# A change to a kernel

A Trainium2 kernel in Tile. Each change is traced through the code before it is run; then its result is given, and at the end why.

## The inputs

From the reference program:

~~~python
D_MODEL = 2048
BATCH = 1
SEQ = 256
DEPTH = 1
CHUNK = 64
N_MIXERS = 2
EPS = 1e-6
GLA_HEADS = 4
GLA_KEY_WIDTH = D_MODEL // 2
GLA_VAL_WIDTH = D_MODEL
GLA_DK = GLA_KEY_WIDTH // GLA_HEADS
GLA_DV = GLA_VAL_WIDTH // GLA_HEADS
GLA_GATE_RANK = 16
GLA_GATE_TEMP = 16.0
GLA_IN_WIDTH = 2 * GLA_KEY_WIDTH + 2 * GLA_VAL_WIDTH + GLA_GATE_RANK
S5_WIDTH = D_MODEL // 2
S5_GROUP = 16
S5_GROUPS = S5_WIDTH // S5_GROUP
S5_STATE = 64
S5_DT_MIN = 1e-3
S5_DT_MAX = 1e-1
S5_EIG_CLIP = -1e-4
MLP_HIDDEN = 4 * D_MODEL
N_HEADS = 8
HEAD_DIM = 128
ATTN_W = N_HEADS * HEAD_DIM
MOBA_BLOCK = 256
MOBA_TOPK = 3
MOBA_QCHUNK = 64
N_BUCKETS = 32
MAX_DISTANCE = 128
LRU_W = D_MODEL // 2
LRU_BLOCKS = 8
LRU_BW = LRU_W // LRU_BLOCKS
LRU_CONV = 4
LRU_C = 8.0
SC_W = D_MODEL // 2
SC_CONV = 3
D_FF = 4 * D_MODEL
N_BRANCH = 3
IN_SPLITS = (ATTN_W, ATTN_W, ATTN_W, LRU_W, LRU_W, SC_W, SC_W, SC_W, N_BRANCH * D_MODEL)
N_IN = sum(IN_SPLITS)
_drawn_inputs = setup_inputs
def setup_inputs(seed=0):
    out = dict(first_inputs(seed))
    for name, value in second_inputs(seed + 1).items():
        if name != "x":
            out[name + "_2"] = value
    return out
def setup_inputs(seed=0):
    import zlib
    import numpy as np
    out = dict(_drawn_inputs(seed))
    spreads = {}
    factors = {'gla_o_norm': 5.062,
     'mlp_norm': 2.989,
     'norm_mix_g_2': 2.793,
     'gate_b_2': 8.0,
     'rel_table_2': 6.578,
     'lru_ba_2': 64.0,
     'lru_bx_2': 28.693,
     'norm_mlp_g_2': 11.793,
     'final_g_2': 7.798,
     'lru_conv_b_2': 7.747}
    for name, (base, spread) in spreads.items():
        noise = np.random.default_rng([zlib.crc32(name.encode()), seed]).standard_normal(out[name].shape)
        drawn = base * np.exp(spread * noise) if base else spread * noise
        out[name] = __import__('jax').numpy.asarray(drawn.astype(out[name].dtype))
    for name, factor in factors.items():
        out[name] = (out[name] * factor).astype(out[name].dtype)
    return out
~~~

## The kernel

This version passes the check below. Parts that the changes do not touch are left out, as marked.

~~~python
import math
from contextlib import ExitStack
import numpy as np
import concourse.bass as bass
from concourse import mybir
from concourse.masks import make_identity
F32 = mybir.dt.float32
F32R = mybir.dt.float32r
AF = mybir.ActivationFunctionType
ALU = mybir.AluOpType
AX = mybir.AxisListType
D = 2048
S = 256
KB = 512
EPS = 1e-6
LOOK = 3
RAW = 3
BUDGET = 1
WARM = 8
NSLOT = 26
class Job:
    def __init__(self, w, kts, act, ev, key, need=None, pre=None, swap=False):
        self.w, self.kts, self.act, self.ev, self.key, self.swap = w, kts, act, ev, key, swap
        self.need = need or (lambda kt: ())
        self.pre = pre
def two_blocks(tc, A, out):
    nc = tc.nc
    es = ExitStack()
    with es:
        cp = es.enter_context(tc.tile_pool(name="cp", bufs=1))
        rawp = es.enter_context(tc.tile_pool(name="rawp", bufs=RAW))
        whp = es.enter_context(tc.tile_pool(name="whp", bufs=LOOK + 1))
        slp = es.enter_context(tc.tile_pool(name="slp", bufs=NSLOT))
        t2p = es.enter_context(tc.tile_pool(name="t2p", bufs=5))
        t1p = es.enter_context(tc.tile_pool(name="t1p", bufs=6))
        smp = es.enter_context(tc.tile_pool(name="smp", bufs=24))
        ps = es.enter_context(tc.tile_pool(name="ps", bufs=2, space=bass.MemoryType.PSUM))
        dr = es.enter_context(tc.tile_pool(name="dr", bufs=1, space=bass.MemoryType.DRAM))
        es.enter_context(tc.manual_schedule())
        V, ACT, PE, POOL = nc.vector, nc.scalar, nc.tensor, nc.gpsimd
        def slot(shape, dt=F32, name="s"):
            return slp.tile(shape, dt, name=name, tag="s")
        def t2(name="t2", shape=(128, 512)):
            return t2p.tile(list(shape), F32, name=name, tag="t2")
        def t1(name="t1"):
            return t1p.tile([128, 256], F32, name=name, tag="t1")
        def sm(n, name="sm"):
            return smp.tile([128, n], F32, name=name, tag="sm")
        def tpt(shape, name="tp"):
            return ps.tile(shape, F32, name=name, tag="tp", bufs=2)
        def flat(ap):
            return ap.rearrange("p a b -> p (a b)")
        active, gens = [], {}
        def start(key, gen):
            rec = [gen, None, False]
            gens[key] = rec
            active.append(rec)
            return rec
        def advance(rec):
            try:
                rec[1] = next(rec[0]) or 0
            except StopIteration:
                rec[2] = True
                active.remove(rec)
        def done(key):
            return key in gens and gens[key][2]
        def tick():
            ready = []
            for rec in list(active):
                w = rec[1]
                if w is None:
                    advance(rec)
                elif isinstance(w, tuple):
                    if done(w):
                        ready.append(rec)
                elif w > 0:
                    rec[1] -= 1
                else:
                    ready.append(rec)
            for rec in ready[:BUDGET if len(active) < 5 else BUDGET + 1]:
                advance(rec)
        def drain(key):
            rec = gens[key]
            while not rec[2]:
                if isinstance(rec[1], tuple):
                    drain(rec[1])
                advance(rec)
        xres = cp.tile([128, 2, D], F32, name="xres")
        cst = cp.tile([128, 128], F32, name="cst")
        ident = cst
        cols = cp.tile([128, 164], F32, name="cols")
        colA, colB = cols[:, 0:48], cols[:, 48:164]
        ones = cp.tile([128, 128], F32, name="ones")
        chm = cp.tile([128, 256], F32, name="chm")
        Dch = cp.tile([128, 8, 4], F32, name="Dch")
        hb2 = cp.tile([128, 16], F32, name="hb2")
        sp2 = cp.tile([128, 8], F32, name="sp2")
        offB = {n: sum(k for _, k in VEC_B[:i]) for i, (n, _) in enumerate(VEC_B)}
        def bc(n, kt):
            o = offB[n] + kt
            return colB[:, o:o + 1]
        jobs = []
        chunks, halves = [], []
        st = {"dma": 0, "split": 0, "hold": False}
        raws, whs = {}, {}
        def plan():
            for j in jobs:
                first = len(halves)
                for g in range(0, len(j.kts), 4):
                    ks = j.kts[g:g + 4]
                    ci = len(chunks)
                    chunks.append((j, ks))
                    for h in range(0, 4, 2):
                        halves.append([j, ci, h, ks[h:h + 2], False, False])
                halves[first][4] = True
                halves[-1][5] = True
        def dma_chunk(pieces=1, between=None):
# ... lines 118 to 122 left out
            raw = rawp.tile([128, 4, KB], F32, name="raw")
# ... lines 124 to 131 left out
        def split_half(hooks=(None, None)):
# ... lines 133 to 140 left out
            wh = whp.tile([128, 2, KB], F32R, name="wh")
            wl = whp.tile([128, 2, KB], F32R, name="wl")
# ... lines 143 to 156 left out
        def mm(o, l, r, a, b):
            PE.matmul(o, l, r, start=a, stop=b)
        def swapped(s, acc, x, wh, wl, first, last):
            def long(n, i):
                mm(acc[n], wh[:, i, n * 128:(n + 1) * 128], flat(x[i]), first and i == 0, last and i == 1)
            def short(n, i):
                mm(acc[n][:, 0:256], wl[:, i, n * 128:(n + 1) * 128], x[i][:, 0, :], False, False)
# ... lines 164 to 172 left out
        def products(s, j, acc, x, wh, wl, first, last, toks=(0, 1)):
            if j.swap:
                swapped(s, acc, x, wh, wl, first, last)
            else:
                for i in range(2):
                    a, b = first and i == 0, last and i == 1
                    for t in toks:
                        xh = x[i][:, 0, t * 128:(t + 1) * 128]
                        xl = x[i][:, 1, t * 128:(t + 1) * 128]
                        mm(acc[t], xh, wh[:, i], a, False)
                        mm(acc[t], xh, wl[:, i], False, False)
                        mm(acc[t], xl, wh[:, i], False, b)
        def run():
            acc = None
            for s in range(len(halves)):
# ... lines 188 to 191 left out
                if is_first:
                    if j.pre:
                        j.pre()
                    acc = [ps.tile([128, KB], F32, name="acc", tag="acc", bufs=6) for _ in range(4 if j.swap else 2)]
# ... lines 196 to 198 left out
                if s == len(halves) - 4:
                    for t in range(2):
                        j.ev.early(t)
                        for q in range(s, s + 4):
# ... lines 203 to 208 left out
                            for h in range(2):
                                c = slice(h * 256, (h + 1) * 256)
                                o = ps.tile([128, KB], F32, name="acc", tag="acc", bufs=6)[:, c]
# ... lines 212 to 222 left out
        def pair_transpose(src, pr, name="tp"):
            tp = tpt([128, 2, 256], name)
            for i in range(2):
                for t in range(2):
                    PE.transpose(tp[:, i, t * 128:(t + 1) * 128], src(t, 2 * pr + i), ident)
            return tp
        def act_tile(name):
            return slot([128, 2, 2, 256], F32R, name)
        def split_pair(dst, src, mul=None):
            h, l = dst[:, :, 0, :], dst[:, :, 1, :]
            if mul is None:
                ACT.activation(h, src, AF.Copy)
                V.tensor_tensor(l, src, h.bitcast(F32), op=ALU.subtract)
            else:
                ACT.activation(h, src, AF.Copy, scale=mul)
                V.scalar_tensor_tensor(l, src, mul, h.bitcast(F32), op0=ALU.mult, op1=ALU.subtract)
        def split_cols(dst, src, cols):
            for i in range(2):
                split_one(dst, src, i, cols[i])
        def split_one(dst, src, i, col):
            h, l = dst[:, i, 0, :], dst[:, i, 1, :]
            ACT.activation(h, src[:, i, :], AF.Copy, scale=col)
            V.scalar_tensor_tensor(l, src[:, i, :], col, h.bitcast(F32), op0=ALU.mult, op1=ALU.subtract)
        def split_any(d, src, pr, cols, mul):
            if cols is None:
                split_pair(d, src, mul)
            else:
                split_cols(d, src, cols[2 * pr:2 * pr + 2])
        def g_turn(full, name, b, cols, mul, rest=1):
            blk = t2p.tile([128, 2, 4, 4, 32], F32, name="blk", tag="blk", bufs=1)
            for t in range(2):
                V.transpose(blk[:, t].rearrange("p f q c -> p (f q c)"), full(t))
            turned = slot([128, 4, 256], F32, "turned")
            to = turned.rearrange("p f (t q c) -> p f t q c", t=2, q=4)
            fr = blk.rearrange("p t f q c -> p f t q c")
            for a in range(4):
                yield 0
                for z in range(4):
                    o, i = to[32 * z:32 * z + 32, :, :, a, :], fr[32 * a:32 * a + 32, :, :, z, :]
                    if z % 2:
                        ACT.activation(o, i, AF.Copy)
                    else:
                        V.tensor_copy(o, i)
            for pr in range(2):
                if rest or not pr:
                    yield 0
                d = T[name, 2 * b + pr] = act_tile("a")
                split_any(d, turned[:, 2 * pr:2 * pr + 2, :], pr, cols, mul)
        def g_split(full, name, b, cols=None, mul=None):
            if b < (2 if name == "o1" else 3):
                yield from g_turn(full, name, b, cols, mul)
                return
            def src(t, i):
                return full(t)[:, i * 128:(i + 1) * 128]
            tps = [pair_transpose(src, 0)]
            yield 0
            tps.append(pair_transpose(src, 1))
            for pr in range(2):
                d = T[name, 2 * b + pr] = act_tile("a")
                split_any(d, tps[pr], pr, cols, mul)
                if pr == 0:
                    yield 0
        def g_sum(acc, dst):
            for n in range(4):
                r = t1("right")
                ACT.activation(r, acc[n][:, 256:512], AF.Copy)
                V.tensor_tensor(dst[:, n, :], acc[n][:, 0:256], r, op=ALU.add)
        def over4(ap):
            return ap[:, None, :].to_broadcast([128, 4, 256])
        def g_bcast(dst, cols):
            dgs = []
            for t in range(2):
                dg = t1("diag")[:, 0:128]
                V.tensor_scalar(dg, ident, cols[:, t:t + 1], None, op0=ALU.mult)
                dgs.append(dg)
            yield 1
            tp = tpt([128, 256], "rb")
            for t in range(2):
                mm(tp[:, t * 128:(t + 1) * 128], ones, dgs[t], True, True)
            yield 0
            V.tensor_copy(dst, tp)
        def rsqrt(dst, ss, n, tag):
            w = dst.shape[1]
            v = sm(w, "v" + tag)
            V.tensor_scalar(v, ss, 1.0 / n, EPS, op0=ALU.mult, op1=ALU.add)
            sq = sm(w, "sq" + tag)
            ACT.activation(sq, v, AF.Sqrt)
            y = sm(w, "y" + tag)
            V.reciprocal(y, sq)
            z = sm(w, "z" + tag)
            V.tensor_tensor(z, y, y, op=ALU.mult)
            V.tensor_tensor(z, z, v, op=ALU.mult)
            V.tensor_scalar(z, z, -0.5, 1.5, op0=ALU.mult, op1=ALU.add)
            V.tensor_tensor(dst, y, z, op=ALU.mult)
        def xblk(t, b):
            return xres[:, t, b * KB:(b + 1) * KB]
        def xsub(t, b, i):
            return xres[:, t, b * KB + i * 128:b * KB + (i + 1) * 128]
        def sumsq(ss, t, b):
            junk = t2("junk")
            ACT.activation(junk, xblk(t, b), AF.Square, accum_out=ss[:, t, b:b + 1])
        def total(dst, ss):
            V.tensor_reduce(dst, ss, axis=AX.X, op=ALU.add)
        T = {}
        def keep(name, n):
            T[name] = cp.tile([128, n], F32, name=name)
            return T[name]
        def stats(name):
            T[name] = cp.tile([128, 2, 4], F32, name=name)
            return T[name]
        w_in = A["gla_w_in"][0]
        xd = A["x"][0].rearrange("(t p) d -> p t d", p=128)
        xtd = A["x_t"].rearrange("(k p) s -> p k s", p=128)
        def load_x(b):
            nc.sync.dma_start(xres[:, :, b * KB:(b + 1) * KB], xd[:, :, b * KB:(b + 1) * KB])
        def load_xt(b, k0=0, k1=4, q=nc.sync):
            if b < 2 and k0 == 0:
                T["xt", b] = slot([128, 4, 256], F32, "xt")
            elif b >= 2:
                T["xt", b] = T["xt", b - 2]
            q.dma_start(T["xt", b][:, k0:k1, :], xtd[:, 4 * b + k0:4 * b + k1, :])
        def prep_xt(b):
            for pr in range(2):
                d = T["x1", 2 * b + pr] = act_tile("a")
                for i in range(2):
                    split_one(d, T["xt", b][:, 2 * pr:2 * pr + 2, :], i, colA[:, 4 * b + 2 * pr + i:4 * b + 2 * pr + i + 1])
                    yield 0
        def prep_x(name, b, cols):
            yield from g_split(lambda t: xblk(t, b), name, b, cols=cols)
        def acts(name):
            return lambda k: T[name, k // 2][:, k % 2]
        def x_need(name):
            return lambda k: ((name, k // 4),) if k >= 4 else ()
        rs1 = keep("rs1", 2)
        rs1h = keep("rs1h", 2)
        R1 = keep("R1", 256)
        R1q = keep("R1q", 256)
        def g_rs1():
            yield 6
            ss = stats("ss1")
            for b in range(5):
                if b < 4:
# ... lines 365 to 373 left out
            V.tensor_scalar(rs1h, rs1, 0.5, None, op0=ALU.mult)
            yield from g_bcast(R1, rs1)
            V.tensor_scalar(R1q, R1, 1.0 / 16.0, None, op0=ALU.mult)
        def ev_q(hf):
            def f(acc):
                q = T["qT", hf] = slot([128, 4, 256], F32, "qT")
                g_sum(acc, q)
                yield ("rs1",)
                V.tensor_tensor(q, q, over4(R1q), op=ALU.mult)
            return f
        def pre_glow():
            wgl = T["wgl"] = t1p.tile([128, 16, 16], F32, name="wgl", tag="t1")
            wgu = T["wgu"] = slot([96, 1024], F32, "wgu")
            nc.sync.dma_start(wgl, w_in[:, 6144:6160].rearrange("(k p) n -> p k n", p=128))
            for i in range(6):
                nc.sync.dma_start(wgu[16 * i:16 * i + 16, :], A["gla_w_gate_up"][0])
            start(("glow",), g_glow())
        def g_glow():
            wgl, wgu = T["wgl"], T["wgu"]
            wgp = [slot([128, 8, 128], F32R, "wgp") for _ in range(2)]
            for i in range(2):
                V.memset(wgp[i].bitcast(F32), 0.0)
            yield 0
            for i in range(2):
                h = wgp[i][:, :, 0:16]
                ACT.activation(h, wgl[:, 8 * i:8 * i + 8, :], AF.Copy)
                V.tensor_tensor(wgp[i][:, :, 16:32], wgl[:, 8 * i:8 * i + 8, :], h.bitcast(F32), op=ALU.subtract)
                for r in (32, 64):
                    ACT.activation(wgp[i][:, :, r:r + 32], wgp[i][:, :, 0:32].bitcast(F32), AF.Copy)
            yield 0
            wgr = slot([96, 1024], F32R, "wgr")
# ... lines 405 to 418 left out
            E = T["E"] = [slot([128, 4, 256], F32, "E") for _ in range(2)]
            U = [slot([128, 4, 256], F32, "U") for _ in range(2)]
# ... lines 421 to 449 left out
            for hf in range(2):
                e4 = E[hf].rearrange("p k (c s) -> p (k c) s", s=64)
                ACT.activation(Dch[:, 4 * hf:4 * hf + 4, :].rearrange("p k c -> p (k c)"), e4[:, :, 63], AF.Exp, scale=1.0 / 16.0)
                u4 = U[hf].rearrange("p k (c s) -> p (k c) s", s=64)
                V.tensor_tensor(u4, e4, e4[:, :, 63:64].to_broadcast([128, 16, 64]), op=ALU.subtract)
                yield 0
                ACT.activation(flat(E[hf]), flat(U[hf]), AF.Exp, scale=-1.0 / 16.0)
                yield 0
            for hf in range(2):
                V.tensor_tensor(E[hf], E[hf], over4(R1), op=ALU.mult)
                yield 0
        def ev_k(hf):
            def f(acc):
                k = T["kT", hf] = slot([128, 4, 256], F32, "kT")
                g_sum(acc, k)
                yield ("glow",)
                V.tensor_tensor(k, k, T["E"][hf], op=ALU.mult)
            return f
        def ev_v(h):
            def f(acc):
                T["v", h] = slot([128, 2, KB], F32, "v")
                ACT.activation(T["v", h][:, 0, :], acc[0], AF.Copy, scale=rs1[:, 0:1])
                V.tensor_scalar(T["v", h][:, 1, :], acc[1], rs1[:, 1:2], None, op0=ALU.mult)
                start(("head", h), g_head(h))
                yield 0
            return f
        def g_head(h):
# ... lines 477 to 481 left out
            P = t2("P", (128, 384))
            POOL.memset(P[64:128, 0:64], 0.0)
            POOL.memset(P[64:128, 256:320], 0.0)
            sc = tpt([128, KB], "sc")
            for c in (3, 2, 1, 0):
                r0 = 64 * (c % 2)
# ... lines 488 to 519 left out
        def ev_r(h):
            def f(acc):
                drain(("head", h))
                oh, cc = T["oh", h], T[f"cc{h}"]
                gt = []
                for t in range(2):
                    th = t2("th")
                    ACT.activation(th, acc[t], AF.Tanh, scale=rs1h[:, t:t + 1])
                    V.scalar_tensor_tensor(oh[:, t, :], th, 1.0, oh[:, t, :], op0=ALU.add, op1=ALU.mult)
                    V.scalar_tensor_tensor(oh[:, t, :], acc[t], cc[:, t:t + 1], oh[:, t, :], op0=ALU.mult, op1=ALU.mult)
                yield 1
                yield from g_split(lambda t: oh[:, t, :], "o1", h,
                                   cols=[bc("o_norm", i) for i in range(4)])
            return f
        def norm_tail(ss, n, name, cols):
            for t in range(2):
                sumsq(ss, t, n)
            yield 0
            yield from prep_x(name, n, cols)
        def finish_norm(key, ss, names):
            def g():
                tot = sm(2, "tot")
                total(tot, ss)
                rsqrt(names[0], tot, D, "n")
                V.tensor_tensor(names[1], names[0], names[0], op=ALU.mult)
                yield 0
            start(key, g())
        def ev_out1(n):
            def f(acc):
                for t in range(2):
                    V.tensor_tensor(xblk(t, n), acc[t], xblk(t, n), op=ALU.add)
                yield 0
                yield from norm_tail(T["ss2"], n, "x2", [bc("mlp_norm", 4 * n + i) for i in range(4)])
                if n == 3:
                    finish_norm("rs2", T["ss2"], (T["rs2"], T["rs2q"]))
            return f
        def job(w, c0, nk, act, ev, key, need=None, pre=None, swap=False):
            jobs.append(Job(w[:, c0:c0 + KB], list(range(nk)), act, ev, key, need, pre, swap))
        X1 = acts("x1")
        nx1 = x_need("x1")
        job(w_in, 0, 16, X1, ev_q(0), ("q", 0), nx1, swap=True)
        job(w_in, KB, 16, X1, ev_q(1), ("q", 1), pre=pre_glow, swap=True)
        for hf in range(2):
            job(w_in, 1024 + hf * KB, 16, X1, ev_k(hf), ("k", hf), swap=True)
        for h in range(4):
            job(w_in, 2048 + h * KB, 16, X1, ev_v(h), ("v", h))
        for h in range(4):
            job(w_in, 4096 + h * KB, 16, X1, ev_r(h), ("r", h))
        for n in range(4):
            job(A["gla_w_out"][0], n * KB, 16, acts("o1"), ev_out1(n), ("out1", n), lambda k: (("r", k // 4),))
        stats("ss2"), keep("rs2", 2), keep("rs2q", 2)
        def mlp(tag, w_up, w_down, xname, xkeys, rskey, rsq, ev_last):
            for hf in range(2):
                for jn in range(8):
                    def ev(acc, hf=hf, jn=jn):
                        ys = []
                        for t in range(2):
                            y = t2("up")
                            ACT.activation(y, acc[t], AF.Relu)
                            V.tensor_tensor(y, y, acc[t], op=ALU.mult)
                            ys.append(y)
                        yield 0
                        yield from g_turn(lambda t: ys[t], (tag, hf), jn, None, None, 0)
                    job(w_up, hf * 4096 + jn * KB, 16, acts(xname), ev, (tag + "up", hf, jn),
                        (lambda k: ((xkeys, k // 4),)) if hf == 0 and jn == 0 else None)
                for n in range(4):
                    def lhs(k, hf=hf):
                        return T[(tag, hf), k // 2][:, k % 2]
                    if hf == 0:
                        def ev(acc, n=n):
                            drain(rskey)
                            for t in range(2):
                                V.scalar_tensor_tensor(xblk(t, n), acc[t], rsq[:, t:t + 1], xblk(t, n), op0=ALU.mult, op1=ALU.add)
                            yield 0
                    else:
                        ev = ev_last(n)
                    job(w_down[hf * 4096:(hf + 1) * 4096, :], n * KB, 32, lhs, ev, (tag + "dn", hf, n),
                        (lambda k, hf=hf: ((tag + "up", hf, k // 4),)) if n == 0 else None,
                        pre=pre_dn.get((tag, hf, n)))
        def bcast(dst, ap, n):
            POOL.dma_start(dst, bass.AP(tensor=ap.tensor, offset=ap.offset, ap=[[0, 128], [1, n]]))
        pre_dn = {}
        def pre_fn():
            T["fn"] = [slot([128, 1024], F32, "fn") for _ in range(2)]
            for i in range(2):
                bcast(T["fn"][i], A["final_norm"][i * 1024:(i + 1) * 1024], 1024)
        pre_dn["m1", 1, 0] = pre_fn
        stats("ss3"), stats("ss4"), keep("r1", 2), keep("r12", 2), keep("R12s", 256)
        T["R12"], T["R12q"] = R1, R1q
        def g_r12():
            tot, tot2, r2 = sm(2, "tot3"), sm(2, "tot4"), sm(2, "r2")
            r1 = T["r1"]
            total(tot, T["ss3"])
            total(tot2, T["ss4"])
            rsqrt(r1, tot, D, "r1")
            V.tensor_tensor(tot2, tot2, r1, op=ALU.mult)
            V.tensor_tensor(tot2, tot2, r1, op=ALU.mult)
            rsqrt(r2, tot2, D, "r2")
            V.tensor_tensor(T["r12"], r1, r2, op=ALU.mult)
            yield from g_bcast(T["R12"], T["r12"])
            V.tensor_scalar(T["R12q"], T["R12"], float(128 ** -0.5), None, op0=ALU.mult)
            V.tensor_tensor(T["R12s"], T["R12"], T["R12"], op=ALU.mult)
            yield 0
        def ev_last1(n):
            def f(acc):
                for t in range(2):
                    V.scalar_tensor_tensor(xblk(t, n), acc[t], T["rs2q"][:, t:t + 1], xblk(t, n), op0=ALU.mult, op1=ALU.add)
                for t in range(2):
                    sumsq(T["ss3"], t, n)
                    V.tensor_tensor(xblk(t, n), xblk(t, n), T["fn"][n // 2][:, (n % 2) * KB:(n % 2 + 1) * KB], op=ALU.mult)
                yield 0
                yield from norm_tail(T["ss4"], n, "x3", [bc("norm_mix", 4 * n + i) for i in range(4)])
                if n == 3:
                    start(("r12",), g_r12())
            return f
        mlp("m1", A["mlp_w_up"][0], A["mlp_w_down"][0], "x2", "out1", "rs2", T["rs2q"], ev_last1)
        w2 = A["w_in_2"][0]
        X3 = acts("x3")
        r12 = T["r12"]
        def scol(j, kt):
            o = 16 + 8 * j + kt
            return colA[:, o:o + 1]
        def rows_scaled(acc, name, dst=None):
            drain(("r12",))
            d = dst if dst is not None else slot([128, 2, KB], F32, name)
            for t in range(2):
                ACT.activation(d[:, t, :], acc[t], AF.Copy, scale=r12[:, t:t + 1])
            return d
        def ev_cols(name, scale):
            def f(acc):
                d = slot([128, 4, 256], F32, "col")
                T[name] = d
                g_sum(acc, d)
                yield ("r12",)
                if scale:
                    V.tensor_tensor(d, d, over4(T[scale]), op=ALU.mult)
            return f
        def ev_sx(b):
            def f(acc):
                bs, cx = T["sb", b], T["sc", b]
                xs = slot([128, 4, 256], F32, "xs")
                g_sum(acc, xs)
                yield ("sc", b)
                yield ("sb", b)
                V.tensor_tensor(flat(cx), flat(cx), flat(xs), op=ALU.mult)
                yield 0
                for c in range(4):
                    kt = 4 * b + c
                    y, u = xs[:, c, :], cx[:, c, :]
                    V.tensor_scalar(y, u, scol(2, kt), None, op0=ALU.mult)
                    V.scalar_tensor_tensor(y[:, 1:], u[:, 0:255], scol(1, kt), y[:, 1:], op0=ALU.mult, op1=ALU.add)
                    V.scalar_tensor_tensor(y[:, 2:], u[:, 0:254], scol(0, kt), y[:, 2:], op0=ALU.mult, op1=ALU.add)
                    V.tensor_tensor(y, y, bs[:, c, :], op=ALU.mult)
                    yield 0
                for p in range(2):
                    d = T["yc", 2 * b + p] = act_tile("yc")
                    ACT.activation(d[:, :, 0, :], xs[:, 2 * p:2 * p + 2, :], AF.Copy)
                yield 0
                for p in range(2):
                    d = T["yc", 2 * b + p]
                    V.tensor_tensor(d[:, :, 1, :], xs[:, 2 * p:2 * p + 2, :], d[:, :, 0, :].bitcast(F32), op=ALU.subtract)
            return f
        def pre_lru():
            T["wa"] = slot([128, 8, 128], F32, "wa")
            T["wx"] = slot([128, 8, 128], F32, "wx")
            POOL.dma_start(T["wa"], A["lru_wa_2"][0].rearrange("g i j -> i g j"))
            POOL.dma_start(T["wx"], A["lru_wx_2"][0].rearrange("g i j -> i g j"))
        def g_lruconst():
            V.tensor_scalar(hb2[:, 0:8], colB[:, offB["ba"]:offB["ba"] + 8], 0.5, None, op0=ALU.mult)
            V.tensor_scalar(hb2[:, 8:16], colB[:, offB["bx"]:offB["bx"] + 8], 0.5, None, op0=ALU.mult)
            lam = colB[:, offB["lam"]:offB["lam"] + 8]
            e, s, q, p = sm(8, "le"), sm(8, "ls"), sm(8, "lq"), sm(8, "lp")
            ACT.activation(e, lam, AF.Abs)
            ACT.activation(e, e, AF.Exp, scale=-1.0)
            yield 0
            V.tensor_scalar(s, e, 2.0, None, op0=ALU.add)
            V.reciprocal(s, s)
            V.tensor_tensor(s, s, e, op=ALU.mult)
            V.tensor_tensor(q, s, s, op=ALU.mult)
            V.tensor_scalar(p, q, 2.0 / 17.0, 2.0 / 15.0, op0=ALU.mult, op1=ALU.add)
            for c in (13, 11, 9, 7, 5, 3, 1):
                V.tensor_tensor(p, p, q, op=ALU.mult)
                V.tensor_scalar(p, p, 2.0 / c, None, op0=ALU.add)
                if c % 4 == 1:
                    yield 0
            V.tensor_tensor(p, p, s, op=ALU.mult)
            V.tensor_scalar(q, lam, -1.0, 0.0, op0=ALU.mult, op1=ALU.max)
            V.tensor_tensor(p, p, q, op=ALU.add)
            V.tensor_scalar(sp2, p, 2.0, None, op0=ALU.mult)
            yield 0
        def ev_xr(b):
            def f(acc):
                xs = slot([128, 4, 256], F32, "xs")
                g_sum(acc, xs)
                yield ("r12",)
                V.tensor_tensor(xs, xs, over4(T["R12"]), op=ALU.mult)
                xc = T["xc", b] = slot([128, 4, 256], F32, "xc")
                for c in range(4):
                    kt = 4 * b + c
                    u, y = xs[:, c, :], xc[:, c, :]
                    V.tensor_scalar(y, u, bc("cw3", kt), bc("cb", kt), op0=ALU.mult, op1=ALU.add)
                    for d in (1, 2, 3):
                        V.scalar_tensor_tensor(y[:, d:], u[:, 0:256 - d], bc(f"cw{3 - d}", kt), y[:, d:],
                                               op0=ALU.mult, op1=ALU.add)
                    yield 0
                yield ("lc",)
                tq = T["tq", b] = slot([128, 4, 256], F32, "tq")
                iv = T["iv", b] = slot([128, 4, 256], F32, "iv")
                for c in range(4):
                    kt = 4 * b + c
                    g = tpt([128, 2, 256], "gate")
                    mm(g[:, 0, :], T["wa"][:, kt, :], xc[:, c, :], True, True)
                    mm(g[:, 1, :], T["wx"][:, kt, :], xc[:, c, :], True, True)
                    yield 0
                    tr, ti = t1("tr"), t1("ti")
                    ACT.activation(tr, g[:, 0, :], AF.Tanh, scale=0.5, bias=hb2[:, kt:kt + 1])
                    ACT.activation(ti, g[:, 1, :], AF.Tanh, scale=0.5, bias=hb2[:, 8 + kt:9 + kt])
                    ACT.activation(tq[:, c, :], tr, AF.Tanh, scale=sp2[:, kt:kt + 1], bias=sp2[:, kt:kt + 1])
                    yield 0
                    V.scalar_tensor_tensor(xc[:, c, :], ti, 1.0, xc[:, c, :], op0=ALU.add, op1=ALU.mult)
                    V.tensor_scalar(tr, tq[:, c, :], 1.0, None, op0=ALU.add)
                    V.reciprocal(iv[:, c, :], tr)
                    yield 0
                yield 0
                ACT.activation(flat(tq), flat(tq), AF.Sqrt)
                yield 0
                for c in range(4):
                    V.tensor_tensor(tq[:, c, :], tq[:, c, :], iv[:, c, :], op=ALU.mult)
                    V.tensor_tensor(tq[:, c, :], tq[:, c, :], xc[:, c, :], op=ALU.mult)
                    V.tensor_scalar(iv[:, c, :], iv[:, c, :], 2.0, -1.0, op0=ALU.mult, op1=ALU.add)
                    V.tensor_tensor_scan(xc[:, c, :], iv[:, c, :], tq[:, c, :], 0.0, op0=ALU.mult, op1=ALU.add)
                    yield 0
            return f
        def ev_gr(b):
            def f(acc):
                gs = slot([128, 4, 256], F32, "gs")
                g_sum(acc, gs)
                yield ("r12",)
                V.tensor_tensor(gs, gs, over4(T["R12"]), op=ALU.mult)
                yield 0
                th = slot([128, 4, 256], F32, "gth")
                ACT.activation(flat(th), flat(gs), AF.Square)
                yield 0
                V.tensor_scalar(flat(th), flat(th), 0.044715, 1.0, op0=ALU.mult, op1=ALU.add)
                V.tensor_tensor(flat(th), flat(th), flat(gs), op=ALU.mult)
                yield 0
                ACT.activation(flat(th), flat(th), AF.Tanh, scale=float(math.sqrt(2.0 / math.pi)))
                yield 0
                V.scalar_tensor_tensor(flat(gs), flat(th), 1.0, flat(gs), op0=ALU.add, op1=ALU.mult)
                yield ("xr", b)
                xc = T["xc", b]
                V.scalar_tensor_tensor(flat(gs), flat(gs), 0.5, flat(xc), op0=ALU.mult, op1=ALU.mult)
                yield 0
                for p in range(2):
                    d = T["yl", 2 * b + p] = act_tile("yl")
                    ACT.activation(d[:, :, 0, :], gs[:, 2 * p:2 * p + 2, :], AF.Copy)
                yield 0
                for p in range(2):
                    d = T["yl", 2 * b + p]
                    V.tensor_tensor(d[:, :, 1, :], gs[:, 2 * p:2 * p + 2, :], d[:, :, 0, :].bitcast(F32), op=ALU.subtract)
            return f
        def gate_jobs(w_o, gcol, gi, j, ylhs, yneed, first, last):
            key = (gi, j)
            def pre():
                T["gb", key] = t2p.tile([128, KB], F32, name="gb", tag="gb", bufs=2)
                bcast(T["gb", key], A["gate_b_2"][0, gcol + j * KB:gcol + (j + 1) * KB], KB)
            def ev_g(acc):
                drain(("r12",))
                th = []
                for t in range(2):
                    z = t2("gz")
                    V.scalar_tensor_tensor(z, acc[t], r12[:, t:t + 1], T["gb", key], op0=ALU.mult, op1=ALU.add)
                    th.append(z)
                T["th", key] = th
                yield 0
                for t in range(2):
                    ACT.activation(th[t], th[t], AF.Tanh, scale=0.5)
            def ev_y(acc):
                drain(("g", key))
                th = T["th", key]
                if first:
                    T["m", j] = slot([128, 2, KB], F32, "m")
                m = T["m", j]
                for t in range(2):
                    if first:
                        V.scalar_tensor_tensor(m[:, t, :], th[t], 1.0, acc[t], op0=ALU.add, op1=ALU.mult)
                    else:
                        V.scalar_tensor_tensor(th[t], th[t], 1.0, acc[t], op0=ALU.add, op1=ALU.mult)
                        V.tensor_tensor(m[:, t, :], m[:, t, :], th[t], op=ALU.add)
                if last:
                    yield 1
                    yield from g_split(lambda t: m[:, t, :], "mt", j, mul=0.5)
                else:
                    yield 0
            job(w2, 8192 + gcol + j * KB, 16, X3, ev_g, ("g", key), pre=pre)
            job(w_o, j * KB, 8, ylhs, ev_y, ("y", key), yneed)
        def pre_bias():
# ... lines 817 to 820 left out
            def g():
# ... lines 822 to 827 left out
                scr = dr.tile([8, 384], F32, name="scr")
                scr2 = dr.tile([128, 3072], F32, name="scr2")
# ... lines 830 to 833 left out
            start(("bias",), g())
        def pre_tz():
            drain(("bias",))
            T["tz"] = []
            scr = T["scr"]
            for p in range(4):
                z = slot([128, 2, 384], F32, "tz")
                o = scr.offset + 2 * p * 384
                POOL.dma_start(z[:, :, 0:128], bass.AP(tensor=scr.tensor, offset=o + 255, ap=[[3071, 128], [384, 2], [1, 128]]))
                POOL.dma_start(z[:, :, 128:384], bass.AP(tensor=scr.tensor, offset=o + 127, ap=[[3071, 128], [384, 2], [1, 256]]))
                T["tz"].append(z)
        def ev_av(b):
            def f(acc):
                v = rows_scaled(acc, "av")
                T["av", b] = v
                T["ya", 2 * b], T["ya", 2 * b + 1] = act_tile("ya"), act_tile("ya")
                for i in range(4):
                    start(("att", 4 * b + i), g_att(4 * b + i))
                yield 0
            return f
        def g_att(h):
# ... lines 855 to 879 left out
            for c in range(3):
                PE.transpose(tp[:, c * 128:(c + 1) * 128], p[:, (0, 128, 256)[c]:(128, 256, 384)[c]], ident)
            pt = t2("pt", (128, 384))
            yield 0
            ACT.activation(pt, tp, AF.Copy)
            yield 0
            o = tpt([128, 256], "ao")
            hs = slice(i * 128, (i + 1) * 128)
            mm(o[:, 0:256], v[:, 0, hs], pt[:, 0:256], True, False)
            mm(o[:, 128:256], v[:, 1, hs], pt[:, 256:384], False, True)
            yield 0
            ACT.activation(d[:, 0, :], o, AF.Copy)
            V.tensor_tensor(d[:, 1, :], o, d[:, 0, :].bitcast(F32), op=ALU.subtract)
        def need3(k):
            return (("m1dn", 1, k // 4),)
        for b in range(2):
            job(w2, 5120 + b * KB, 16, X3, ev_cols(("sb", b), "R12"), ("sb", b), need3 if b == 0 else None,
                pre=pre_bias if b == 0 else lambda: start(("lc",), g_lruconst()), swap=True)
            job(w2, 6144 + b * KB, 16, X3, ev_cols(("sc", b), "R12s"), ("sc", b), swap=True)
            job(w2, 7168 + b * KB, 16, X3, ev_sx(b), ("sx", b), pre=pre_lru if b else None, swap=True)
        for b in range(2):
            job(w2, 3072 + b * KB, 16, X3, ev_xr(b), ("xr", b), swap=True)
            job(w2, 4096 + b * KB, 16, X3, ev_gr(b), ("gr", b), swap=True)
        for j in range(4):
            gate_jobs(A["w_sc_o_2"][0], 4096, "c", j, acts("yc"), lambda k: (("sx", k // 4),), True, False)
        for b in range(2):
            job(w2, 0 + b * KB, 16, X3, ev_cols(("aq", b), "R12q"), ("aq", b), pre=pre_tz if b == 0 else None, swap=True)
            job(w2, 1024 + b * KB, 16, X3, ev_cols(("ak", b), "R12"), ("ak", b), swap=True)
            job(w2, 2048 + b * KB, 16, X3, ev_av(b), ("av", b))
        for j in range(4):
            gate_jobs(A["w_lru_o_2"][0], 2048, "b", j, acts("yl"), lambda k: (("xr", k // 4), ("gr", k // 4)), False, False)
        for j in range(4):
            gate_jobs(A["w_attn_o_2"][0], 0, "a", j, acts("ya"),
                      lambda k: (("av", k // 4), ("att", k)), False, True)
        stats("ss5"), keep("rs5", 2), keep("rs5q", 2)
        def ev_out2(n):
            def f(acc):
                for t in range(2):
                    V.scalar_tensor_tensor(xblk(t, n), xblk(t, n), T["r1"][:, t:t + 1], acc[t], op0=ALU.mult, op1=ALU.add)
                yield 0
                yield from norm_tail(T["ss5"], n, "x5", [bc("norm_mlp", 4 * n + i) for i in range(4)])
                if n == 3:
                    finish_norm("rs5", T["ss5"], (T["rs5"], T["rs5q"]))
            return f
        for n in range(4):
            job(A["w_out_2"][0], n * KB, 16, acts("mt"), ev_out2(n), ("out2", n), lambda k: (("y", ("a", k // 4)),))
        def pre_fg():
            T["fg"] = [slot([128, 1024], F32, "fg") for _ in range(2)]
            for i in range(2):
                bcast(T["fg"][i], A["final_g_2"][i * 1024:(i + 1) * 1024], 1024)
# ... lines 930 to 932 left out
        def ev_last2(n):
            def fgb():
                return T["fg"][n // 2][:, (n % 2) * KB:(n % 2 + 1) * KB]
            def add(acc, t):
                V.scalar_tensor_tensor(xblk(t, n), acc[t], T["rs5q"][:, t:t + 1], xblk(t, n), op0=ALU.mult, op1=ALU.add)
            def f(acc):
                for t in range(2):
                    add(acc, t)
                yield 0
                for t in range(2):
                    sumsq(T["ss6"], t, n)
                yield 0
                for t in range(2):
                    V.tensor_tensor(xblk(t, n), xblk(t, n), fgb(), op=ALU.mult)
            def early(t):
                pre = T["pre6", t] = sm(1, "pre6")
                total(pre, T["ss6"][:, t, 0:3])
                V.tensor_scalar(pre, pre, 1.0 / D, EPS, op0=ALU.mult, op1=ALU.add)
            def most(acc, t):
                V.scalar_tensor_tensor(xblk(t, n), acc[t], T["rs5q"][:, t:t + 1], xblk(t, n), op0=ALU.mult, op1=ALU.add)
            def part(o, t, h):
# ... lines 954 to 964 left out
                V.scalar_tensor_tensor(v, sq, 1.0 / D, pre, op0=ALU.mult, op1=ALU.add)
            def scale(t):
                v, y, z, r = T["pre6", t], sm(1, "y6"), sm(1, "z6"), T["rs6"][:, t:t + 1]
                ACT.activation(y, v, AF.Sqrt)
                V.reciprocal(y, y)
                V.scalar_tensor_tensor(z, y, y, v, op0=ALU.mult, op1=ALU.mult)
                V.tensor_scalar(z, z, -0.5, 1.5, op0=ALU.mult, op1=ALU.add)
                V.tensor_tensor(r, y, z, op=ALU.mult)
                V.tensor_scalar(xblk(t, 3), T["xg", t], r, None, op0=ALU.mult)
                ACT.activation(xblk(t, 2), xblk(t, 2), AF.Copy, scale=r)
                nc.sync.dma_start(od[:, t, 1024:2048], xres[:, t, 1024:2048])
                V.tensor_scalar(xres[:, t, 0:1024], xres[:, t, 0:1024], r, None, op0=ALU.mult)
                nc.sync.dma_start(od[:, t, 0:1024], xres[:, t, 0:1024])
# ... lines 978 to 997 left out
        def first(k):
            split_one(T["x1", k // 2], T["xt", 0][:, k - k % 2:k - k % 2 + 2, :], k % 2, colA[:, k:k + 1])
# ... lines 1000 to 1006 left out
            def late(b=b):
                if b > 1:
                    yield 2 * b - 3
                yield from prep_xt(b)
                if b == 1:
                    load_xt(3)
# ... lines 1013 to 1015 left out
_INS = ["x", "gla_norm", "gla_w_in", "gla_w_gate_up", "gla_b_gate", "gla_o_norm", "gla_w_out", "mlp_norm",
# ... lines 1017 to 1020 left out
VEC_B = [("mlp_norm", 16), ("o_norm", 4), ("norm_mix", 16), ("norm_mlp", 16), ("cw0", 8), ("cw1", 8), ("cw2", 8),
         ("cw3", 8), ("cb", 8), ("ba", 8), ("bx", 8), ("lam", 8)]
VECS = ["gla_norm", "sc_conv_w_2", "gla_b_gate", "mlp_norm", "gla_o_norm", "norm_mix_g_2", "norm_mlp_g_2",
        "lru_conv_w_2", "lru_conv_b_2", "lru_ba_2", "lru_bx_2", "lru_lambda_2"]
def laid_out(host):
    cols = [host[n].reshape(-1, 128).T for n in VECS]
    return {"x_t": np.ascontiguousarray(host["x"][0].T), "c_cols": np.ascontiguousarray(np.concatenate(cols, axis=1))}
def constants():
    onehot = np.zeros((32, 384), np.float32)
    for i in range(256):
        n = 255 - i
        b = n if n < 16 else min(31, 16 + int(math.log(n / 16) / math.log(8) * 16 + 1e-9))
        onehot[b, i] = 1.0
    return {"c_onehot": onehot}
def kernel(**inputs):
# ... lines 1036 to 1044 left out
    for n, a in host.items():
        arrays[f"in_{n}"] = a
        aps[n] = nc.dram_tensor(f"in_{n}", a.shape, mybir.dt.from_np(a.dtype), kind="ExternalInput").ap()
    out = nc.dram_tensor("out_0", (1, S, D), F32, kind="ExternalOutput").ap()
# ... lines 1049 to 1053 left out
~~~

## The check

Each version is built for the chip and then run in the instruction-level simulator with its race detector on. The run must end, and the outputs must be finite and agree with the reference within bounds. A version can fail by a data race, a semaphore race, a deadlock, NaN or inf, wrong values, a read of memory that it has not written, or a refusal by the build. The simulator fills memory that was never written with NaN and refuses most reads of bytes that still belong to an earlier tile. Tile gives a tile its slot at its first write; tiles of one tag take their slots in the order in which the code first writes them, while other ready work may be reordered; a deadlock over slots is found when the kernel is built. The race detector takes semaphore waits and drains, with what follows from them, as order. Queue order serves between TensorE's matmuls and transposes, except in the row-tile case below; on another engine it does not order a compute instruction's write after an earlier compute instruction's read, whatever the distance. It also counts as data races, when nothing orders them, two engines on one PSUM bank and 32-partition quadrant, reads included; two matmuls from different row tiles of one tiling mode into one bank and quadrant; and two Pool instructions in which different Q7 cores both read or both write the same 16 partitions, the cores being counted from each operand's start partition. A wait on an engine's compute instruction covers its earlier compute instructions. Most reads of SBUF or PSUM bytes last written under another tensor's name are refused, padding included.

## Change 1, to the kernel above

~~~diff
--- before.py
+++ after.py
@@ -68,6 +68,8 @@
             ready = []
             for rec in list(active):
                 w = rec[1]
+                if rec[2]:
+                    continue
                 if w is None:
                     advance(rec)
                 elif isinstance(w, tuple):
@@ -78,7 +80,8 @@
                 else:
                     ready.append(rec)
             for rec in ready[:BUDGET if len(active) < 5 else BUDGET + 1]:
-                advance(rec)
+                if not rec[2]:
+                    advance(rec)
         def drain(key):
             rec = gens[key]
             while not rec[2]:
@@ -248,11 +251,10 @@
                 split_pair(d, src, mul)
             else:
                 split_cols(d, src, cols[2 * pr:2 * pr + 2])
-        def g_turn(full, name, b, cols, mul, rest=1):
+        def g_moves(full, turned):
             blk = t2p.tile([128, 2, 4, 4, 32], F32, name="blk", tag="blk", bufs=1)
             for t in range(2):
                 V.transpose(blk[:, t].rearrange("p f q c -> p (f q c)"), full(t))
-            turned = slot([128, 4, 256], F32, "turned")
             to = turned.rearrange("p f (t q c) -> p f t q c", t=2, q=4)
             fr = blk.rearrange("p t f q c -> p f t q c")
             for a in range(4):
@@ -263,6 +265,9 @@
                         ACT.activation(o, i, AF.Copy)
                     else:
                         V.tensor_copy(o, i)
+        def g_turn(full, name, b, cols, mul, rest=1):
+            turned = slot([128, 4, 256], F32, "turned")
+            yield from g_moves(full, turned)
             for pr in range(2):
                 if rest or not pr:
                     yield 0
@@ -287,6 +292,19 @@
                 r = t1("right")
                 ACT.activation(r, acc[n][:, 256:512], AF.Copy)
                 V.tensor_tensor(dst[:, n, :], acc[n][:, 0:256], r, op=ALU.add)
+        def g_rows_cols(acc, dst, cols=None):
+            rows = []
+            for t in range(2):
+                y = t2("rows")
+                if cols is None:
+                    ACT.activation(y, acc[t], AF.Copy)
+                elif t == 0:
+                    ACT.activation(y, acc[t], AF.Copy, scale=cols[:, t:t + 1])
+                else:
+                    V.tensor_scalar(y, acc[t], cols[:, t:t + 1], None, op0=ALU.mult)
+                rows.append(y)
+            yield 0
+            yield from g_moves(lambda t: rows[t], dst)
         def over4(ap):
             return ap[:, None, :].to_broadcast([128, 4, 256])
         def g_bcast(dst, cols):
@@ -377,7 +395,10 @@
         def ev_q(hf):
             def f(acc):
                 q = T["qT", hf] = slot([128, 4, 256], F32, "qT")
-                g_sum(acc, q)
+                if hf:
+                    yield from g_rows_cols(acc, q)
+                else:
+                    g_sum(acc, q)
                 yield ("rs1",)
                 V.tensor_tensor(q, q, over4(R1q), op=ALU.mult)
             return f
@@ -461,7 +482,7 @@
         def ev_k(hf):
             def f(acc):
                 k = T["kT", hf] = slot([128, 4, 256], F32, "kT")
-                g_sum(acc, k)
+                yield from g_rows_cols(acc, k)
                 yield ("glow",)
                 V.tensor_tensor(k, k, T["E"][hf], op=ALU.mult)
             return f
@@ -558,9 +579,9 @@
         X1 = acts("x1")
         nx1 = x_need("x1")
         job(w_in, 0, 16, X1, ev_q(0), ("q", 0), nx1, swap=True)
-        job(w_in, KB, 16, X1, ev_q(1), ("q", 1), pre=pre_glow, swap=True)
+        job(w_in, KB, 16, X1, ev_q(1), ("q", 1), pre=pre_glow)
         for hf in range(2):
-            job(w_in, 1024 + hf * KB, 16, X1, ev_k(hf), ("k", hf), swap=True)
+            job(w_in, 1024 + hf * KB, 16, X1, ev_k(hf), ("k", hf))
         for h in range(4):
             job(w_in, 2048 + h * KB, 16, X1, ev_v(h), ("v", h))
         for h in range(4):
@@ -604,8 +625,8 @@
             for i in range(2):
                 bcast(T["fn"][i], A["final_norm"][i * 1024:(i + 1) * 1024], 1024)
         pre_dn["m1", 1, 0] = pre_fn
-        stats("ss3"), stats("ss4"), keep("r1", 2), keep("r12", 2), keep("R12s", 256)
-        T["R12"], T["R12q"] = R1, R1q
+        stats("ss3"), stats("ss4"), keep("r1", 2), keep("r12", 2), keep("r12s", 2), keep("r12q", 2)
+        T["R12"] = R1
         def g_r12():
             tot, tot2, r2 = sm(2, "tot3"), sm(2, "tot4"), sm(2, "r2")
             r1 = T["r1"]
@@ -616,10 +637,9 @@
             V.tensor_tensor(tot2, tot2, r1, op=ALU.mult)
             rsqrt(r2, tot2, D, "r2")
             V.tensor_tensor(T["r12"], r1, r2, op=ALU.mult)
+            V.tensor_scalar(T["r12q"], T["r12"], float(128 ** -0.5), None, op0=ALU.mult)
+            V.tensor_tensor(T["r12s"], T["r12"], T["r12"], op=ALU.mult)
             yield from g_bcast(T["R12"], T["r12"])
-            V.tensor_scalar(T["R12q"], T["R12"], float(128 ** -0.5), None, op0=ALU.mult)
-            V.tensor_tensor(T["R12s"], T["R12"], T["R12"], op=ALU.mult)
-            yield 0
         def ev_last1(n):
             def f(acc):
                 for t in range(2):
@@ -647,12 +667,9 @@
             return d
         def ev_cols(name, scale):
             def f(acc):
-                d = slot([128, 4, 256], F32, "col")
-                T[name] = d
-                g_sum(acc, d)
-                yield ("r12",)
-                if scale:
-                    V.tensor_tensor(d, d, over4(T[scale]), op=ALU.mult)
+                drain(("r12",))
+                d = T[name] = slot([128, 4, 256], F32, "col")
+                yield from g_rows_cols(acc, d, T[scale])
             return f
         def ev_sx(b):
             def f(acc):
@@ -893,9 +910,9 @@
         def need3(k):
             return (("m1dn", 1, k // 4),)
         for b in range(2):
-            job(w2, 5120 + b * KB, 16, X3, ev_cols(("sb", b), "R12"), ("sb", b), need3 if b == 0 else None,
-                pre=pre_bias if b == 0 else lambda: start(("lc",), g_lruconst()), swap=True)
-            job(w2, 6144 + b * KB, 16, X3, ev_cols(("sc", b), "R12s"), ("sc", b), swap=True)
+            job(w2, 5120 + b * KB, 16, X3, ev_cols(("sb", b), "r12"), ("sb", b), need3 if b == 0 else None,
+                pre=pre_bias if b == 0 else lambda: start(("lc",), g_lruconst()))
+            job(w2, 6144 + b * KB, 16, X3, ev_cols(("sc", b), "r12s"), ("sc", b))
             job(w2, 7168 + b * KB, 16, X3, ev_sx(b), ("sx", b), pre=pre_lru if b else None, swap=True)
         for b in range(2):
             job(w2, 3072 + b * KB, 16, X3, ev_xr(b), ("xr", b), swap=True)
@@ -903,8 +920,8 @@
         for j in range(4):
             gate_jobs(A["w_sc_o_2"][0], 4096, "c", j, acts("yc"), lambda k: (("sx", k // 4),), True, False)
         for b in range(2):
-            job(w2, 0 + b * KB, 16, X3, ev_cols(("aq", b), "R12q"), ("aq", b), pre=pre_tz if b == 0 else None, swap=True)
-            job(w2, 1024 + b * KB, 16, X3, ev_cols(("ak", b), "R12"), ("ak", b), swap=True)
+            job(w2, 0 + b * KB, 16, X3, ev_cols(("aq", b), "r12q"), ("aq", b), pre=pre_tz if b == 0 else None)
+            job(w2, 1024 + b * KB, 16, X3, ev_cols(("ak", b), "r12"), ("ak", b))
             job(w2, 2048 + b * KB, 16, X3, ev_av(b), ("av", b))
         for j in range(4):
             gate_jobs(A["w_lru_o_2"][0], 2048, "b", j, acts("yl"), lambda k: (("xr", k // 4), ("gr", k // 4)), False, False)
~~~

### Trace

1. The diff, hunk by hunk.
 - `tick` skips a record with `rec[2]` set, in both the scan and the ready loop.
 - `g_turn` is cut in two: `g_moves` holds the `blk` tile (tag `blk`, one buffer), two V transposes and 16 copies; `g_turn` makes `turned` first.
 - New `g_rows_cols`: two `t2` tiles [128,512] (tag `t2`, five buffers), filled from `acc[0]` and `acc[1]`, then `g_moves` into `dst`.
 - `ev_q(1)` and `ev_k` call it; their jobs lose `swap=True`, so `acc` becomes two banks instead of four.
 - `R12s` and `R12q` [128,256] are replaced by columns `r12s`, `r12q` [128,2]; `T["R12q"]` no longer aliases `R1q`.
 - `g_r12` writes the columns before `g_bcast` and loses its last `yield 0`.
 - `ev_cols` drains `("r12",)` and scales rows; the `sb`, `sc`, `aq`, `ak` jobs lose `swap`.

2. `tick`. Can an advance finish another record that is still in the local list? Yes: `ev_cols` calls `drain(("r12",))` from within `advance`, so `r12` may reach its end while it stands in `ready`. A second `advance` would meet `StopIteration` and call `active.remove(rec)` on an absent record. `if not rec[2]` blocks that in the ready loop, and `if rec[2]: continue` blocks it in the scan.

3. Layout of a non-swapped job. `products` issues `mm(acc[t], xh, wh[:, i], ...)`, so `acc[t]` has 128 tokens on partitions and 512 output columns. The three products are xh·wh, xh·wl and xl·wh. The swapped path is partly left out, but its printed `long` and `short` lines carry the same terms, and `g_sum` adds its two halves. No term is lost on the printed side.

4. Index check of `g_moves`. A V transpose works on 32×32 blocks, as the Trainium skill states for VectorE, so `blk[32a+i, t, f, z, c]` holds `rows[t][32a+c, 128f+32z+i]`. The copy writes `to[32z+i, f, t, a, c]`. First trip a=0, z=0: partition i, token 128t+c, column 128f+i. Middle a=2, z=1: partition 32+i, token 128t+64+c, column 128f+32+i. Last a=3, z=3: partition 96+i, token 128t+96+c, column 128f+96+i. The destination [128,4,256] is columns on partitions, block f and tokens free, which is what `g_sum` used to give. All 4×4×2×4 blocks are written, so no byte is left as NaN.

5. Legality. `ACT.activation(y, acc[t], AF.Copy, scale=cols[:, t:t + 1])` reads PSUM and writes SBUF F32. `V.tensor_scalar` has one PSUM tensor and a [128,1] pointer scalar. The transposes read SBUF `rows`. The quadrant-changing copies each have one tensor input, so the hang described for two SBUF inputs in different quadrants does not arise. `acc[0]` and `acc[1]` are separate tiles of 2 KiB, one bank each, so ACT on one and V on the other do not share a bank.

6. Scaling. `sb` used R12, `sc` R12s, `aq` R12q and `ak` R12 along tokens. Now tokens are partitions, and `cols[:, t:t+1]` for token half t is the same number. `r12q` is r12·128^-0.5; `r12s` is r12·r12. `q` and `k` keep a plain copy and the later products with `R1q` and `E`. Values agree up to rounding.

7. Who writes the columns before the read? `keep("r12s", 2)` and `keep("r12q", 2)` give the tiles; `g_r12` writes both after `T["r12"]`. Is `("r12",)` in `gens` when `ev_cols` first drains? `need3` asks for `("m1dn", 1, k // 4)`; k=12 asks for n=3, and `ev_last1(3)` starts `r12` at its end. The evaluator of `sb 0` follows all 16 k. The key exists and the drain emits the writes first. The printed users of `R12s` and `R12q` are gone; `T["R12"]` is still written by `g_bcast`, used by `ev_xr` and `ev_gr` after `yield ("r12",)`.

8. Does the drain of `r12` meet a full `tp` tag? `g_bcast` takes one of two. The x3 split of n=3 ends before `r12` starts. `bias` may run beside it, and `pre_bias` is partly left out; one tile held there still leaves one. The printed lines show no second holder.

9. `ev_sx` reads `T["sb", b]` and `T["sc", b]` at its first advance. The new `ev_cols` sets `T[name]` before its first yield, and `w is None` is advanced without budget. Its first use of the bytes follows `yield ("sc", b)` and `yield ("sb", b)`. Order stands.

10. The single `blk` buffer. If two generators are within `g_moves` at once, the later V transpose waits on copies of the earlier tile that stand behind it on V: a cycle. Can that happen? After starting, a record needs one advance to the transposes and four more for the copies. `tick` takes ready records in the order of `active`, so with budget 1 the earlier mover (always `yield 0`) is finished before the later one goes on. With five or more active, two are advanced, and two movers could go together if they are the first two ready.
 For q1, k0, k1 the earlier record is `glow`, with `rs1` and `q0` perhaps still present; their yields are partly left out. With `glow`, `q1`, `k0` alone the count is three, budget 1. For `sb 0`, `sc 0` the others printed are `bias` and later `sx 0`: four, budget 1. For `aq 1`, `ak 1` the four `att` records come first; as they finish, the count falls below five before two movers lead. No printed line forces the overlap.

11. The `t2` tag, five buffers. Each pending user of `g_rows_cols` holds two until its transposes. Two pending hold four; a third pending would ask for six. That needs q1 to make no second advance during sixteen halves, behind `glow`. `glow` prints yields 1, 1, 4 and 2, its middle left out, and it started eight halves before q1's evaluator. In the `aq 1`, `ak 1` stretch the `att` records stand ahead, and `pt` takes one `t2`: four plus one is five. The gate's `gz` pair follows eight halves after `av 1`. Tight, but a sixth is not shown; the tick count per half in `run` is left out. This stays open as a possible deadlock.

12. `g_turn` for the older users. `turned` is named before `blk` is written, but a slot comes at first write, and both first writes keep their places. The `s` tag: `col`, the `qT` of `ev_q(1)` and `kT` are now first written a few advances later, so they hold a slot for a shorter time. PSUM: a job takes two of six `acc` banks instead of four. SBUF: `cp` loses one 1 KiB tile and gains two columns.

13. Races. `dst` is written on ACT and V by quadrant and read on V or TensorE afterwards; the next use of `blk` and `rows` is by tile release, which Tile orders with semaphores. The deletion of the last `yield 0` in `g_r12` removes no wait on the chip, since a yield only shapes the order of issue.

14. Weighing. Data, layout, legality and first writes close. What remains is a deadlock over `blk` or `t2` (steps 10 and 11), possible only if left-out yields delay a mover for long. The riskiest new access is the transpose into the single `blk`; the oldest-first `ready[:BUDGET ...]` is what keeps one mover at a time. The forecast is that the version passes, with deadlock as the main alternative.

Verdict before the run: it passes the check (chance of passing: 64 in 100).

### Result

The version deadlocked.

~~~text
DeadlockException: Deadlock detected!
Tile gb_12797 (needed by I-12798, InstDMACopy from kernel.py::621) is waiting for a slot of tag 'gb' (without tag= or offset=, a tile's tag is its name) of pool 't2p' (bufs=2); all of that tag's slots are held by gb_12232, gb_12530.
Tile raw_12297 (needed by I-12298, InstDMACopy from kernel.py::132) is waiting for a slot of tag 'raw' (without tag= or offset=, a tile's tag is its name) of pool 'rawp' (bufs=3); all of that tag's slots are held by raw_12151, raw_12189, raw_12240.
Tile blk_12290 (needed by I-12291, InstStreamTranspose from kernel.py::257) is waiting for a slot of tag 'blk' (without tag= or offset=, a tile's tag is its name) of pool 't2p' (bufs=1); all of that tag's slots are held by blk_12229.
If the tiles on a line above must be live at the same time, raise bufs= for their tag or give some of them another tag.
  line 1066, in kernel: with _tile.TileContext(nc) as tc:
~~~

## Trying a fix

Step 10 found this fault: blk_12290 waits for the single blk buffer held by blk_12229, so a second mover's transpose precedes the first mover's remaining copies. The waits of raw_12297 and gb_12797 follow. With the single `blk` buffer kept, a repair must emit those copies first, and safely under drain too.

~~~diff
--- before.py
+++ after.py
@@ -252,5 +252,5 @@
             else:
                 split_cols(d, src, cols[2 * pr:2 * pr + 2])
-        def g_moves(full, turned):
+        def g_steps(full, turned):
             blk = t2p.tile([128, 2, 4, 4, 32], F32, name="blk", tag="blk", bufs=1)
             for t in range(2):
@@ -266,4 +266,9 @@
                     else:
                         V.tensor_copy(o, i)
+        def g_moves(full, turned):
+            for _ in st.get("moves", ()):
+                pass
+            own = st["moves"] = g_steps(full, turned)
+            yield from own
         def g_turn(full, name, b, cols, mul, rest=1):
             turned = slot([128, 4, 256], F32, "turned")
~~~

A new mover first runs the previous mover's generator to its end, so the last reader of the old blk stands before the next transpose on V and ACT. The earlier outer generator then finds it exhausted and goes on. Without overlap the issue order is unchanged, and no buffer is added. Owed copies may write their destination earlier, a small risk for tag s. A sixth t2 tile, left open in step 11, is the main remaining risk. Chance of passing: 82 in 100.

The patched version passed the check.

The run confirms that no deadlock is left and that the outputs agree; it does not show which two generators overlapped, and the patched version was not run on a chip. The patch cures the fault. It gives up the pacing of the owed copies when two movers meet, since they are then issued in one burst. All printed users of `blk` go through `g_moves`, so no other printed place needs mending.

## Why change 1 failed

Under `manual_schedule` V takes its instructions in the order in which the code issues them, and a one-buffer tile is released only after its last read. A transpose into the next `blk` that stands before `V.tensor_copy` reads of the old one therefore waits on work behind it. The kernel before the change had one `blk` too, but these jobs used `g_sum`, which never touched it.

On a chip. The build stops while the instructions are being ordered, so no program exists and nothing reaches a chip.

The trace in hindsight. Step 10 found the right cycle and closed it wrongly with "as they finish, the count falls below five before two movers lead". It counted only the first four `att` records. The printed loop `for i in range(4): start(("att", 4 * b + i), g_att(4 * b + i))` runs again in `ev_av(1)`, appending four more after `aq 1` and `ak 1`. Two movers plus four is at least six (`av 1` itself may be a seventh), so the budget can be two just when the movers stand first. The message does not name the pair, and `g_att` is partly left out, so this pair is only likely. Writing out `active` after `av 1` would have shown the risk.

Step 14 repeated the error: `ready[:BUDGET ...]` does not keep one mover at a time, since the slice can hold two. Both steps also leave out that `drain` advances a record outside that slice, whatever its place in `active`.

Step 11's suspicion about `t2` is not what the message reports; no line of it names that tag. The patched version keeps the same five `t2` buffers and passed, so the shortage did not arise on its schedule.

To carry over. When new generators share a one-buffer tile across yields, list the active records at each point where others are started, and check whether the scheduler's budget or a drain can bring a second user to its first write of the tile before the first user has issued its last read.
